# A change to a kernel

A Trainium2 kernel in Tile. Each change is traced through the code before it is run; then its result is given, and at the end why.

## The inputs

From the reference program:

~~~python
D_MODEL = 1024
BATCH = 1
SEQ = 512
DEPTH = 1
DEC_BATCH = 1
DEC_SEQ = 512
PAST_LEN = 128
MEM_LEN = 256
MLA_HEADS = 8
Q_LORA = 384
KV_LORA = 256
QK_NOPE = 64
QK_ROPE = 32
V_HEAD = 64
ROPE_THETA = 10000.0
Q_BLOCK = 128
RWKV_HEADS = 8
RWKV_HEAD = 64
RWKV_DIM = RWKV_HEADS * RWKV_HEAD
DECAY_LORA = 64
AAA_LORA = 64
GATE_LORA = 128
X_HEADS = 4
X_HEAD = 128
D_FF = 2816
N_BRANCH = 2
LN_EPS = 1e-5
RMS_EPS = 1e-6
GN_EPS = 64e-5
ALPHA = (2 * DEPTH) ** 0.25
BETA = (8 * DEPTH) ** -0.25
SEG_Q = Q_LORA
SEG_KV = KV_LORA + QK_ROPE
SEG_RWKV = 3 * RWKV_DIM + 2 * DECAY_LORA + AAA_LORA + GATE_LORA
SEG_GATE = N_BRANCH * D_MODEL
D_IN = SEG_Q + SEG_KV + SEG_RWKV + SEG_GATE
OFF_KV = SEG_Q
OFF_RWKV = OFF_KV + SEG_KV
OFF_GATE = OFF_RWKV + SEG_RWKV
R_WD = 3 * RWKV_DIM
R_AD = R_WD + 2 * DECAY_LORA
R_GD = R_AD + AAA_LORA
kernel_name = 'hybrid_mla_rwkv7_macaron_deepnorm_encoder'
~~~

The reference program's inputs, by name, type and shape:

~~~text
x_prompt: float32 [1, 512, 1024]
x_sample: float32 [1, 512, 1024]
mem_prompt: float32 [1, 256, 1024]
mem_sample: float32 [1, 256, 1024]
ln1_g: float32 [1, 1024]
ln1_b: float32 [1, 1024]
ffn1_wgu: float32 [1, 1024, 5632]
ffn1_wd: float32 [1, 2816, 1024]
w_in: float32 [1, 1024, 4576]
b_gate: float32 [1, 2048]
q_norm_g: float32 [1, 384]
w_uq: float32 [1, 384, 768]
kv_norm_g: float32 [1, 256]
w_ukv: float32 [1, 256, 1024]
p_mla: float32 [1, 512, 1024]
mu_prev: float32 [1, 1856]
mu_next: float32 [1, 1856]
w0: float32 [1, 2, 512]
w_up: float32 [1, 2, 64, 512]
a0: float32 [1, 512]
a_up: float32 [1, 64, 512]
g_up: float32 [1, 128, 512]
k_k: float32 [1, 512]
k_a: float32 [1, 512]
r_k: float32 [1, 8, 64]
lnx_g: float32 [1, 512]
lnx_b: float32 [1, 512]
p_rwkv: float32 [1, 512, 1024]
w_o: float32 [1, 1024, 1024]
ln2_g: float32 [1, 1024]
ln2_b: float32 [1, 1024]
mem_g: float32 [1, 1024]
mem_b: float32 [1, 1024]
w_cq: float32 [1, 1024, 512]
w_ckv: float32 [1, 1024, 1024]
w_co: float32 [1, 512, 1024]
ln3_g: float32 [1, 1024]
ln3_b: float32 [1, 1024]
ffn2_wgu: float32 [1, 1024, 5632]
ffn2_wd: float32 [1, 2816, 1024]
ln4_g: float32 [1, 1024]
ln4_b: float32 [1, 1024]
~~~

## The kernel

This version passes the check below. Parts that the changes do not touch are left out, as marked.

~~~python
import math
from contextlib import ExitStack
from itertools import chain
import numpy as np
import concourse.bass as bass
import concourse.tile as tile
from concourse import mybir
from concourse._compat import with_exitstack
F32 = mybir.dt.float32
F32R = mybir.dt.float32r
AF = mybir.ActivationFunctionType
ALU = mybir.AluOpType
AX = mybir.AxisListType
PSUM = bass.MemoryType.PSUM
DRAM = bass.MemoryType.DRAM
P = 128
T = 512
G = 2
D = 1024
KT = 8
NF = 22
CHUNKS = [4, 4, 4, 4, 3, 3]
H = 8
HP = 4
C = 64
NC = 8
MEM = 256
ALPHA = 2.0**0.25
LN_EPS = 1e-5
RMS_EPS = 1e-6
GN_EPS = 64e-5
DEC = math.exp(-0.5)
MLA_SCALE = 96.0**-0.5
X_SCALE = 128.0**-0.5
def ffn_blocks(gu, dn):
    out, f0 = [], 0
    for nf in CHUNKS:
        for f in range(f0, f0 + nf):
            out += [(gu, k, f) for k in range(KT)] + [(gu, k, NF + f) for k in range(KT)]
        out += [(dn, f, n) for n in range(KT) for f in range(f0, f0 + nf)]
        f0 += nf
    return out
def tiles_of(w, ns, ks):
    return [(w, k, n) for n in ns for k in range(ks)]
IN_X = 15
STREAM_A = (
# ... lines 47 to 55 left out
A_END = len(STREAM_A) // 8
A_FILL = A_END - 16
B_FILL = 12
STREAM_B = (
# ... lines 60 to 68 left out
VEC = {}
# ... lines 70 to 77 left out
NVEC = _at
class Stream:
    def __init__(self, nc, parts, per, low, ahead=0):
        self.nc, self.per, self.low, self.ahead, self.ready = nc, per, low, ahead, []
        self.loads = []
        for dram, lo, hi in parts:
            self.loads += [(dram, s, min(s + per, hi)) for s in range(lo, hi, per)]
        self.blk, self.cur, self.n, self.k = 8, None, 0, 0
    def use(self, *pools):
        self.pools = pools
        return self
    def next_slot(self):
        while len(self.ready) <= self.ahead and (self.loads or self.n):
            self.ready.append(self.load_slot())
        return self.ready.pop(0)
    def load_slot(self):
        nc = self.nc
        pool, raw_bufs, hl_bufs = self.pools[self.k % len(self.pools)]
        if self.n == 0:
            dram, lo, hi = self.loads.pop(0)
            self.raw = pool.tile([P, self.per, 1024], F32, name="wraw", tag="wraw", bufs=raw_bufs)
            nc.sync.dma_start(out=self.raw[:, : hi - lo], in_=dram[:, lo:hi])
            self.n, self.i = hi - lo, 0
        hl = pool.tile([P, 2, 1024], F32R, name="whl", tag="whl", bufs=hl_bufs)
        r = self.raw[:, self.i]
        nc.scalar.copy(hl[:, 0], r)
        self.low.tensor_tensor(out=hl[:, 1], in0=r, in1=hl[:, 0].bitcast(F32), op=ALU.subtract)
        self.i, self.n = self.i + 1, self.n - 1
        if self.n == 0:
            self.k += 1
        return hl
    def block(self):
        if self.blk == 8:
            self.cur, self.blk = self.next_slot(), 0
        b = self.blk
        self.blk += 1
        return self.cur[:, 0, b * P : (b + 1) * P], self.cur[:, 1, b * P : (b + 1) * P]
    def blocks(self, n):
        return [self.block() for _ in range(n)]
    def wide(self):
        assert self.blk in (4, 8)
        if self.blk == 8:
            self.cur, self.blk = self.next_slot(), 0
        b = self.blk
        self.blk += 4
        return self.cur[:, 0, b * P : (b + 4) * P], self.cur[:, 1, b * P : (b + 4) * P]
class Ctx:
    pass
def order(tc, inst, prev):
    if prev is not None:
        tc.add_manual_dep(
            inst.ins, prev.ins.name,
            mybir.DependencyInfo(mybir.DependencyClass.NoSync, mybir.DependencyReason.DATA),
            reason="groups of one bank in turn",
        )
    return inst
class Bank:
    BANKS = {"a": 4, "b": 2, "c": 2}
    def __init__(self, k, tag):
        self.k, self.t, self.last = k, k.ps.tile([P, 512], F32, name="ps", tag=tag, bufs=self.BANKS[tag]), None
    def mm(self, out, a, b, start=True, stop=True):
        k = self.k
        self.last = order(k.tc, k.nc.tensor.matmul(out, a, b, start=start, stop=stop), self.last)
        if k.in_order:
            k.pe_last = order(k.tc, self.last, k.pe_last)
    def tr(self, out, a, ident):
        self.last = order(self.k.tc, self.k.nc.tensor.transpose(out, a, ident), self.last)
    def prod_by(self, out, pairs, per):
        for i in range(0, len(pairs), per):
            self.prod(out, pairs[i : i + per], i == 0, i + per >= len(pairs))
            yield
    def prod(self, out, pairs, first=True, last=True):
        n = len(pairs)
        for i, ((ah, al), (bh, bl)) in enumerate(pairs):
            self.mm(out, ah, bh, start=first and i == 0, stop=False)
            self.mm(out, ah, bl, start=False, stop=False)
            self.mm(out, al, bh, start=False, stop=last and i == n - 1)
def split(nc, hi, lo, src, low=None):
    nc.scalar.copy(hi, src)
    (low or nc.vector).tensor_tensor(out=lo, in0=src, in1=hi.bitcast(F32), op=ALU.subtract)
class Acts:
    def __init__(self, pool, tag, bufs, kts, name):
        self.h, self.l = [], []
        for i in range((kts + 3) // 4):
            self.h.append(pool.tile([P, 4, T], F32R, name=f"{name}h{i}", tag=tag, bufs=bufs))
            self.l.append(pool.tile([P, 4, T], F32R, name=f"{name}l{i}", tag=tag, bufs=bufs))
    def hi(self, k):
        return self.h[k // 4][:, k % 4]
    def lo(self, k):
        return self.l[k // 4][:, k % 4]
    def pair(self, k):
        return self.hi(k), self.lo(k)
def rstd_of(k, sb, var, tag):
    nc = k.nc
    r = sb.tile([P, 2, var.shape[-1]], F32, name="rs", tag=f"rs_{tag}", bufs=2)
    nc.scalar.activation(out=r[:, 0], in_=var, func=AF.Sqrt)
    nc.vector.reciprocal(out=r[:, 0], in_=r[:, 0])
    nc.vector.tensor_tensor(out=r[:, 1], in0=r[:, 0], in1=r[:, 0], op=ALU.mult)
    nc.vector.tensor_tensor(out=r[:, 1], in0=r[:, 1], in1=var, op=ALU.mult)
    nc.vector.tensor_scalar(out=r[:, 1], in0=r[:, 1], scalar1=-0.5, scalar2=1.5, op0=ALU.mult, op1=ALU.add)
    nc.vector.tensor_tensor(out=var, in0=r[:, 0], in1=r[:, 1], op=ALU.mult)
def spread(k, cols):
    b = Bank(k, "c")
    for i in range(4):
        b.mm(b.t[:, i * P : (i + 1) * P], cols[:, i : i + 1].to_broadcast([P, P]), k.ident)
    return b.t
class Norm:
    def __init__(self, k, sb, y, g, b):
        self.k, self.sb, self.y, self.g, self.b = k, sb, y, g, b
        self.s1 = sb.tile([P, T], F32, name="ln_s1", tag="ln_s1", bufs=2)
        self.s2 = sb.tile([P, T], F32, name="ln_s2", tag="ln_s2", bufs=2)
    def add(self, n):
        nc, y = self.k.nc, self.y
        sq = self.s2 if n == 0 else self.sb.tile([P, T], F32, name="sq", tag="sq", bufs=1)
        nc.scalar.activation(out=sq, in_=y[:, n], func=AF.Square)
        if n == KT - 1:
            self.sq = sq
        elif n:
            nc.gpsimd.tensor_tensor(out=self.s1, in0=y[:, 0] if n == 1 else self.s1, in1=y[:, n], op=ALU.add)
            nc.vector.tensor_tensor(out=self.s2, in0=self.s2, in1=sq, op=ALU.add)
    def stats(self):
        k, nc, sb = self.k, self.k.nc, self.sb
        st = Bank(k, "c")
        for o, parts in ((0, (self.s1, self.y[:, KT - 1])), (4, (self.s2, self.sq))):
            for b in range(4):
                for i, t in enumerate(parts):
                    st.mm(st.t[:, o + b : o + b + 1], t[:, b * P : (b + 1) * P], k.mean, start=i == 0, stop=i == 1)
        m = sb.tile([P, 3, 4], F32, name="ln_m", tag="ln_m", bufs=2)
        mean, rstd, shift = m[:, 0], m[:, 1], m[:, 2]
        nc.vector.tensor_copy(m[:, 0:2], st.t[:, 0:8].rearrange("p (a b) -> p a b", b=4))
        nc.vector.scalar_tensor_tensor(out=shift, in0=mean, scalar=-1.0, in1=mean, op0=ALU.mult, op1=ALU.mult)
        nc.vector.scalar_tensor_tensor(
            out=rstd, in0=shift, scalar=LN_EPS / ALPHA**2, in1=rstd, op0=ALU.add, op1=ALU.add)
        rstd_of(k, sb, rstd, "ln")
        nc.vector.scalar_tensor_tensor(out=shift, in0=mean, scalar=-1.0, in1=rstd, op0=ALU.mult, op1=ALU.mult)
        self.r = spread(k, rstd)
        self.sh = sb.tile([P, T], F32, name="ln_sh", tag="ln_sh", bufs=2)
        nc.scalar.copy(self.sh, spread(k, shift))
    def apply(self, xs=None, after=None):
        k, nc, y = self.k, self.k.nc, self.y
        for n in range(KT):
            z = self.sb.tile([P, T], F32, name="z", tag="z", bufs=2)
            nc.vector.tensor_tensor(out=z, in0=y[:, n], in1=self.r, op=ALU.mult)
            (nc.vector if n % 4 == 0 else nc.gpsimd).tensor_tensor(out=z, in0=z, in1=self.sh, op=ALU.add)
            nc.scalar.activation(out=y[:, n], in_=z, func=AF.Identity, scale=k.v(self.g, n), bias=k.v(self.b, n))
            if xs is not None:
                split(nc, xs.hi(n), xs.lo(n), y[:, n])
            if after is not None:
                after(n)
def ffn(k, st, sb, hpool, htag, hbufs, xs, x32, norms, applied, beside=()):
    nc = k.nc
    for ci, nf in enumerate(CHUNKS):
        last = ci == len(CHUNKS) - 1
        hs = []
        for f0 in range(0, nf, 2):
            fs = range(f0, min(f0 + 2, nf))
            major = [[f] for f in fs] if f0 else [fs]
            for part in major:
                w = [(st.blocks(KT), st.blocks(KT)) for _ in part]
                h = [hpool.tile([P, 2, G, T], F32R, name="h", tag=htag, bufs=hbufs) for _ in part]
                for g in range(G):
                    xp = [xs[g].pair(i) for i in range(KT)]
                    for (gate, up), hf in zip(w, h):
                        pg, pu = Bank(k, "a"), Bank(k, "a")
                        pg.prod(pg.t, list(zip(gate, xp)))
                        pu.prod(pu.t, list(zip(up, xp)))
                        s = sb.tile([P, T], F32, name="s", tag="s", bufs=2)
                        nc.scalar.activation(out=s, in_=pg.t, func=AF.Silu)
                        nc.vector.tensor_tensor(out=s, in0=s, in1=pu.t, op=ALU.mult)
                        split(nc, hf[:, 0, g], hf[:, 1, g], s)
                hs += h
        next(iter(beside), None)
        down = st.blocks(KT * nf)
        def row(g, n):
            pd = Bank(k, "b")
            pd.prod(pd.t, [(down[n * nf + j], (hs[j][:, 0, g], hs[j][:, 1, g])) for j in range(nf)])
            y = x32[g][:, n]
            nc.vector.scalar_tensor_tensor(out=y, in0=pd.t, scalar=0.5 / ALPHA, in1=y, op0=ALU.mult, op1=ALU.add)
            if last:
                norms[g].add(n)
        if not last:
            for n in range(KT):
                for g in range(G):
                    row(g, n)
    finish(norms, row, applied)
def finish(norms, row, applied):
    for g in range(G):
        for n in range(KT):
            row(g, n)
        if g == 0:
            norms[0].stats()
    applied(0)
    norms[1].stats()
    applied(1)
@with_exitstack
def kernel_body(
    ctx: ExitStack,
    tc: tile.TileContext,
    x_t: bass.AP,
    mem: bass.AP,
    wa: bass.AP,
    wb: bass.AP,
# ... lines 280 to 283 left out
    rope: bass.AP,
    out_t: bass.AP,
):
    nc = tc.nc
    k = Ctx()
    k.tc, k.nc = tc, nc
    k.in_order, k.pe_last = False, None
    def pool(name, side="left", space=None):
        kw = {} if space is None else {"space": space}
        return tc.tile_pool(name=name, bufs=1, side=side, reuse_waits="tile", **kw)
    dr = ctx.enter_context(tc.tile_pool(name="scratch", bufs=1, space=DRAM))
    def scratch(name, shape):
        return dr.tile(shape, F32, name=name)
    d_x1 = [scratch(f"d_x1_{g}", [P, KT, T]) for g in range(G)]
    d_gate = [scratch(f"d_gate_{n}", [P, G, T]) for n in range(16)]
    d_rw = [[scratch(f"d_rw_{h}_{g}", [P, 6, T]) for g in range(G)] for h in range(HP)]
# ... lines 300 to 308 left out
    d_mt = scratch("d_mt", [P, KT, T])
# ... lines 310 to 312 left out
    cc = cp.tile([P, 3 * P + P + 2], F32, name="cc")
    k.ident = cc[:, 0:P]
    mask = [cc[:, P : 2 * P], cc[:, 2 * P : 3 * P]]
    blk = cc[:, 3 * P : 4 * P]
    blk2 = cc[:, 4 * P : 4 * P + 2]
    k.ones = cp.tile([P, 1], F32, name="ones")
    nc.vector.memset(k.ones, 1.0)
    k.mean = cp.tile([P, 1], F32, name="mean")
    nc.vector.memset(k.mean, 1.0 / D)
    vc = cp.tile([P, NVEC], F32, name="vc")
    nc.sync.dma_start(out=vc, in_=vec)
    def v(name, i=0, rows=slice(0, P)):
        return vc[rows, VEC[name][0] + i : VEC[name][0] + i + 1]
    def vall(name):
        return vc[:, VEC[name][0] : VEC[name][0] + VEC[name][1]]
    k.v = v
    c0 = cp.tile([P, 15], F32, name="c0")
    nc.vector.tensor_tensor(out=c0, in0=vall("mu_prev"), in1=vall("mu_next"), op=ALU.add)
    nc.vector.tensor_scalar(out=c0, in0=c0, scalar1=-1.0, scalar2=1.0, op0=ALU.mult, op1=ALU.add)
    def scaled(name, f):
        t = cp.tile([P, VEC[name][1]], F32, name=f"sc_{name}")
        nc.vector.tensor_scalar(out=t, in0=vall(name), scalar1=f, scalar2=None, op0=ALU.mult)
        return t
# ... lines 336 to 338 left out
    bon = cp.tile([P, HP, G, NC], F32, name="bon")
    rs = ExitStack()
    wpa = rs.enter_context(pool("wa", "right"))
    xpool = rs.enter_context(pool("xs", "right"))
    sa = Stream(nc, [(wa, 0, A_FILL)], 1, nc.vector).use((wpa, 2, 4))
    k.ps = ctx.enter_context(pool("banks", space=PSUM))
    with pool("f1") as fp:
        x32 = [fp.tile([P, KT, T], F32, name=f"x32_{g}", tag=f"x32_{g}") for g in range(G)]
        xs = []
        for g in range(G):
            a = Acts(xpool, "x", 8, KT, "x")
            sa.ready.append(sa.load_slot())
            for n in range(KT):
                if n % 2 == 0:
                    nc.sync.dma_start(out=x32[g][:, n : n + 2], in_=x_t[:, g, n : n + 2])
                split(nc, a.hi(n), a.lo(n), x32[g][:, n])
                if (g, n) in ((0, 3), (1, 0)):
                    sa.ready.append(sa.load_slot())
            xs.append(a)
        nc.sync.dma_start(out=cc, in_=cst)
        x1 = [None, None]
        norms = [Norm(k, fp, x32[g], "ln1_g", "ln1_b") for g in range(G)]
        def applied1(g):
            x1[g] = Acts(xpool, "x", 8, KT, "x")
            def store(m):
                if m % 2:
                    nc.sync.dma_start(out=d_x1[g][:, m - 1 : m + 1], in_=x32[g][:, m - 1 : m + 1])
            norms[g].apply(x1[g], store)
        ffn(k, sa, fp, fp, "h", 4, xs, x32, norms, applied1, memory_norm(k, fp, mem, d_mt))
    def gate_out(n, g, h, t):
        nc.scalar.activation(out=t, in_=h, func=AF.Tanh, scale=0.5, bias=hbg[:, n : n + 1])
        nc.sync.dma_start(out=d_gate[n][:, g], in_=t)
    with pool("p2") as sb:
        def tmp(tag, bufs):
            return sb.tile([P, T], F32, name=tag, tag=tag, bufs=bufs)
        def pair_tile(name, pool=sb):
            return pool.tile([P, 2, G, T], F32R, name=name, tag="pair", bufs=1)
        def low_rank(i, rows=P):
            raw = tmp("sq", 2)
            nc.sync.dma_start(out=raw[:rows], in_=lora[:rows, i])
            t = sb.tile([P, 2, T], F32R, name="lw", tag="lw", bufs=1)
            split(nc, t[:rows, 0], t[:rows, 1], raw[:rows])
            return t
        qtab = sb.tile([P, T], F32, name="qtab")
        nc.sync.dma_start(out=qtab, in_=rope)
        rmask = sb.tile([P, NC, C], F32, name="rmask")
# ... lines 385 to 387 left out
        def proj(w, g):
            b = Bank(k, "a")
            b.prod(b.t, list(zip(w, [x1[g].pair(i) for i in range(KT)])))
            return b.t
        def aux():
            return Bank(k, "b")
        def shifted(h, i, rows=P):
            t = tmp("sh", 3)
            nc.scalar.activation(out=t[:rows], in_=h[:rows], func=AF.Identity, scale=c0[:rows, i : i + 1])
            nc.vector.scalar_tensor_tensor(
                out=t[:rows, 1:T], in0=h[:rows, 0 : T - 1], scalar=v("mu_prev", i)[:rows], in1=t[:rows, 1:T],
                op0=ALU.mult, op1=ALU.add)
            nc.vector.scalar_tensor_tensor(
                out=t[:rows, 0 : T - 1], in0=h[:rows, 1:T], scalar=v("mu_next", i)[:rows], in1=t[:rows, 0 : T - 1],
                op0=ALU.mult, op1=ALU.add)
            return t
        with pool("p2c") as sc:
            def compressed(n, gname):
                w = [sa.blocks(KT) for _ in range(n)]
                s2, cs = [], [[], []]
                for g in range(G):
                    s2.append(sc.tile([P, T], F32, name="s2", tag="s2", bufs=2))
                    for i in range(n):
                        t = sc.tile([P, T], F32, name="c32", tag="c32", bufs=6)
# ... lines 412 to 417 left out
                def rest():
                    prs = [sc.tile([P, 2, G, T], F32R, name="cx", tag="cx", bufs=3) for _ in range(n)]
                    for g in range(G):
# ... lines 421 to 423 left out
                        m = sc.tile([P, 4], F32, name="rms", tag="rms", bufs=2)
# ... lines 425 to 513 left out
        with pool("mla") as sm:
            gen = mla(k, sm, d_q, d_k, d_kr, d_vm, d_o)
            def attend(n):
                for _ in range(n):
                    next(gen, None)
            lw = low_rank(1, 64)
            for h in range(HP):
# ... lines 521 to 523 left out
                for g in range(G):
# ... lines 525 to 534 left out
                    m = sb.tile([P, 8], F32, name="kkn", tag="kkn", bufs=2)
                    nc.vector.tensor_scalar(out=m, in0=b.t[:, 0:8], scalar1=1e-24, scalar2=None, op0=ALU.max)
                    rstd_of(k, sb, m, "kk")
                    b = Bank(k, "b")
                    mw = tmp("u", 1)
                    nc.vector.tensor_copy(mw.rearrange("p (a v) -> p a v", v=C), m.unsqueeze(2).to_broadcast([P, 8, C]))
                    for i in range(4):
                        b.mm(b.t[:, i * P : i * P + P], mw[:, i * P : i * P + P], k.ident)
# ... lines 543 to 556 left out
                    attend(3)
                w = sa.blocks(KT)
                for g in range(G):
                    r = shifted(proj(w, g), 4 + 3 * h)
                    nc.sync.dma_start(out=d_rw[h][g][:, 0], in_=r)
                    q = tmp("sq", 2)
                    nc.vector.scalar_tensor_tensor(out=q, in0=r, scalar=v("r_k", h), in1=kp[g], op0=ALU.mult, op1=ALU.mult)
                    b = Bank(k, "b")
                    for e in range(2):
                        rows, to = slice(64 * e, 64 * e + 64), slice(64 - 64 * e, 128 - 64 * e)
                        for c in range(NC):
                            b.mm(b.t[to, c : c + 1], q[rows, c * C : c * C + C], k.ones[rows])
                    nc.vector.tensor_copy(bon[:, h, g], b.t[:, 0:NC])
                    attend(3)
                w = sa.blocks(KT)
                for g in range(G):
                    t = shifted(proj(w, g), 5 + 3 * h)
                    tr = tmp("sq", 2)
                    nc.scalar.copy(tr, t[:, ::-1])
                    for d, src in ((0, t), (1, tr)):
                        b = aux()
                        for e in range(2):
                            rows, to = slice(64 * e, 64 * e + 64), slice(64 - 64 * e, 128 - 64 * e)
                            for c in range(NC):
                                b.mm(b.t[to, c * C : c * C + C], src[rows, c * C : c * C + C], k.ident[rows, rows])
                        vt = tmp("st", 2)
                        (nc.scalar.copy if d else nc.vector.tensor_copy)(vt, b.t)
                        nc.sync.dma_start(out=d_v[h][g][:, d], in_=vt)
                    attend(3)
# ... lines 586 to 590 left out
    def load_split(sb, src, lows=(nc.gpsimd,)):
        x = Acts(sb, "x", 4, KT, "x")
        for n in range(KT):
            t = sb.tile([P, T], F32, name="t", tag="t", bufs=2)
            nc.sync.dma_start(out=t, in_=src[:, n])
            split(nc, x.hi(n), x.lo(n), t, lows[n % len(lows)])
        return x
    def gate_work(g):
        with pool("gx", "right") as sb:
            x = load_split(sb, d_x1[g], (nc.gpsimd,) if g else (nc.gpsimd, nc.vector))
            yield
            for n in range(16):
                b = Bank(k, "a")
                yield from b.prod_by(b.t, list(zip(sf.blocks(KT), [x.pair(i) for i in range(KT)])), 2)
                gate_out(n, g, b.t, sb.tile([P, T], F32, name="t", tag="t", bufs=2))
    def memory_work():
        with pool("mk", "right") as sb:
            yield from memory(k, sb, sf, load_split(sb, d_mt), d_xk, d_xv)
    def mla_work():
        with pool("pm", "right") as sb:
            os_ = []
            for g in range(G):
                a = Acts(sb, "o", 4, 4, "o")
                for h in range(HP):
                    t = sb.tile([P, T], F32, name="ot", tag="ot", bufs=2)
# ... lines 616 to 619 left out
            for n in range(KT):
                w = sf.blocks(4)
                gt = sb.tile([P, G, T], F32, name="gt", tag="gt", bufs=1)
# ... lines 623 to 631 left out
        rec.beside = chain(gate_work(0), gate_work(1), memory_work(), mla_work())
# ... lines 633 to 641 left out
    sbs = Stream(nc, [(wb, B_FILL, len(STREAM_B) // 8)], 1, nc.vector).use((wpf, 2, 2))
    sb = ctx.enter_context(pool("tail"))
    def tmp(tag):
        return sb.tile([P, T], F32, name=tag, tag=tag, bufs=2)
    x32 = [sb.tile([P, KT, T], F32, name=f"x32_{g}", tag=f"x32_{g}") for g in range(G)]
    def acts(kts, name):
        return Acts(sb, "xs", 12, kts, name)
    def norms_of(i):
        return [Norm(k, sb, x32[g], f"ln{i}_g", f"ln{i}_b") for g in range(G)]
    ys = []
# ... lines 652 to 659 left out
    with pool("mixin", "right") as sm:
        for n in range(KT):
            w = sbs.blocks(4)
            gt = sm.tile([P, G, T], F32, name="gt", tag="gt", bufs=6)
            at = sm.tile([P, G, T], F32, name="at", tag="gt", bufs=6)
# ... lines 665 to 677 left out
    sbs.use((wpf, 2, 2), (wpb, 2, 2))
    def sum_row(norm, g, n, b, f):
        y = x32[g][:, n]
        nc.vector.scalar_tensor_tensor(out=y, in0=b.t, scalar=f, in1=y, op0=ALU.mult, op1=ALU.add)
        norm.add(n)
    norms = norms_of(2)
    w = []
    def mix_row(g, n):
        b = Bank(k, "a")
        b.prod(b.t, list(zip(w[n], [mix[g].pair(i) for i in range(KT)])))
        sum_row(norms[g], g, n, b, 0.5 / ALPHA)
# ... lines 689 to 703 left out
    def queries(g):
        for h in range(4):
            b = Bank(k, "a")
            yield from b.prod_by(b.t, list(zip(w[h], [x2[g].pair(i) for i in range(KT)])), 2)
            split(nc, qs[g].hi(h), qs[g].lo(h), b.t)
    def memory_of(g):
        kv = [sb.tile([P, 2, 4, MEM], F32R, name=n, tag="xs", bufs=12) for n in ("xk", "xv")]
        for i in range(2):
            t = tmp("z")
            nc.sync.dma_start(out=t, in_=d_xk[:, 2 * i : 2 * i + 2, g * MEM : g * MEM + MEM])
            t = t.rearrange("p (h t) -> p h t", t=MEM)
            split(nc, kv[0][:, 0, 2 * i : 2 * i + 2], kv[0][:, 1, 2 * i : 2 * i + 2], t)
            t = tmp("z")
            nc.sync.dma_start(out=t, in_=d_xv[2 * g + i])
            t = t.rearrange("p (h t) -> p h t", t=MEM)
            split(nc, kv[1][:, 0, 2 * i : 2 * i + 2], kv[1][:, 1, 2 * i : 2 * i + 2], t)
        return kv
    def attend(g):
        kx, vx = kvs[g]
        vx = vx.rearrange("p a (b h) (i c) -> p a b (h i) c", b=2, c=P)
        def scores(h, qb):
            qh, ql = qs[g].pair(h)
            cols = slice(qb * P, qb * P + P)
            b = Bank(k, "b")
            b.prod(b.t[:, 0:MEM], [((qh[:, cols], ql[:, cols]), (kx[:, 0, h], kx[:, 1, h]))])
            return softmax(k, sb, b.t[:, 0:MEM], X_SCALE)
        todo = [(h, qb) for h in range(4) for qb in range(4)]
        pr = scores(*todo[0])
        for i, (h, qb) in enumerate(todo):
            yield
            nxt = scores(*todo[i + 1]) if i < 15 else None
            if qb % 2 == 0:
                pt = sb.tile([P, 2, 2, MEM], F32R, name="xpt", tag="xpt", bufs=1)
            b = Bank(k, "c")
            for kb in range(2):
                b.tr(b.t[:, kb * P : kb * P + P], pr[:, kb * P : kb * P + P], k.ident)
            cols = slice(qb % 2 * P, qb % 2 * P + P)
            split(nc, pt[:, 0, :, cols], pt[:, 1, :, cols], b.t[:, 0:MEM].rearrange("p (a b) -> p a b", b=P))
            if qb % 2:
                b = Bank(k, "a")
                o = b.t[:, 0:MEM]
                b.prod(o, [((vx[:, 0, kb, h], vx[:, 1, kb, h]), (pt[:, 0, kb], pt[:, 1, kb])) for kb in range(2)])
                cols = slice((qb - 1) * P, (qb + 1) * P)
                split(nc, xo[g].hi(h)[:, cols], xo[g].lo(h)[:, cols], o)
            pr = nxt
    def out_rows(g):
        for n in range(KT):
            b = Bank(k, "a")
            yield from b.prod_by(b.t, list(zip(w[n], [xo[g].pair(i) for i in range(4)])), 2)
            sum_row(norms[g], g, n, b, 1.0 / ALPHA)
    def both(a, b):
        for _ in a:
            next(b, None)
        for _ in b:
            pass
# ... lines 759 to 767 left out
    norms = norms_of(3)
    both(attend(1), out_rows(0))
    norms[0].stats()
    for _ in out_rows(1):
        pass
    x3 = [None, None]
    for g in range(G):
        if g:
            norms[g].stats()
        x3[g] = acts(KT, "x")
        norms[g].apply(x3[g])
    norms = norms_of(4)
    def applied2(g):
        norms[g].apply(None, lambda m: nc.sync.dma_start(out=out_t[:, g, m], in_=x32[g][:, m]))
    ffn(k, sbs, sb, sb, "xs", 12, x3, x32, norms, applied2)
def softmax(k, sb, s, scale):
    nc = k.nc
    n = s.shape[-1]
    st = sb.tile([P, 4], F32, name="sm_s", tag="sm_s", bufs=4)
    pr = sb.tile([P, n], F32, name="sm_p", tag="sm_p", bufs=2)
    nc.vector.reduce_max(out=st[:, 0:1], in_=s, axis=AX.X)
    nc.vector.tensor_scalar(out=st[:, 1:2], in0=st[:, 0:1], scalar1=-scale, scalar2=None, op0=ALU.mult)
    nc.scalar.activation(out=pr, in_=s, func=AF.Exp, scale=scale, bias=st[:, 1:2], accum_out=st[:, 2:3])
    nc.vector.reciprocal(out=st[:, 3:4], in_=st[:, 2:3])
    nc.vector.tensor_scalar(out=pr, in0=pr, scalar1=st[:, 3:4], scalar2=None, op0=ALU.mult)
    return pr
def mla(k, sb, d_q, d_k, d_kr, d_vm, d_o):
    nc = k.nc
    for g in range(G):
        for h in range(H):
            vm = sb.tile([P, 4, C], F32, name="vm", tag="vm", bufs=1)
            nc.sync.dma_start(out=vm, in_=d_vm[g][:, :, h * C : h * C + C])
            vhl = sb.tile([P, 2, 4, C], F32R, name="vhl", tag="vhl", bufs=2)
            split(nc, vhl[:, 0], vhl[:, 1], vm)
            q32 = sb.tile([P, T], F32, name="q32", tag="q32", bufs=1)
            nc.sync.dma_start(out=q32, in_=d_q[h][g])
            k32 = sb.tile([P, T], F32, name="k32", tag="k32", bufs=1)
# ... lines 805 to 807 left out
            qp = sb.tile([P, 2, T], F32R, name="qp", tag="qp", bufs=2)
            kp = sb.tile([P, 2, T], F32R, name="kp", tag="kp", bufs=2)
            split(nc, qp[:, 0], qp[:, 1], q32)
            split(nc, kp[:, 0], kp[:, 1], k32)
            pt = sb.tile([P, 2, 4, T], F32R, name="pt", tag="pt", bufs=1)
            def scores(qb):
                cols = slice(qb * P, qb * P + P)
                b = Bank(k, "c")
                b.prod(b.t, [((qp[:, 0, cols], qp[:, 1, cols]), (kp[:, 0], kp[:, 1]))])
                return softmax(k, sb, b.t, MLA_SCALE)
            prs = {0: scores(0)}
            for qb in range(4):
                yield
                if qb < 3:
                    prs[qb + 1] = scores(qb + 1)
                cols = slice(qb * P, qb * P + P)
                b = Bank(k, "c")
                for kb in range(4):
                    b.tr(b.t[:, kb * P : kb * P + P], prs[qb][:, kb * P : kb * P + P], k.ident)
                split(nc, pt[:, 0, :, cols], pt[:, 1, :, cols], b.t.rearrange("p (a b) -> p a b", b=P))
            b = Bank(k, "c")
            b.prod(b.t[0:64], [((vhl[:, 0, kb], vhl[:, 1, kb]), (pt[:, 0, kb], pt[:, 1, kb])) for kb in range(4)])
            o = sb.tile([64, T], F32, name="o", tag="o", bufs=1)
            nc.scalar.copy(o, b.t[0:64])
            nc.sync.dma_start(out=d_o[h // 2][g][e : e + 64], in_=o)
def memory_norm(k, sb, mem, d_mt):
    nc = k.nc
    for j in range(4):
        z = sb.tile([P, D], F32, name="mem", tag="mem", bufs=1)
        nc.sync.dma_start(out=z, in_=mem[:, j])
        st = sb.tile([P, 2, 6], F32, name="bst", tag="bst", bufs=2)
        for i in range(2):
            nc.vector.bn_stats(out=st[:, i], in_=z[:, i * T : i * T + T])
        ag = sb.tile([P, 4], F32, name="bag", tag="bag", bufs=2)
        nc.vector.bn_aggr(out=ag[:, 0:2], in_=st)
        nc.vector.tensor_scalar(out=ag[:, 1:2], in0=ag[:, 1:2], scalar1=LN_EPS, scalar2=None, op0=ALU.add)
        rstd_of(k, sb, ag[:, 1:2], "m")
        nc.vector.tensor_scalar(
            out=z, in0=z, scalar1=ag[:, 0:1], scalar2=ag[:, 1:2], op0=ALU.subtract, op1=ALU.mult)
        for i in range(2):
            b = Bank(k, "c")
            t = sb.tile([P, 4, P], F32, name="mt", tag="mt", bufs=2)
            for q in range(4):
                b.tr(b.t[:, q * P : q * P + P], z[:, (4 * i + q) * P : (4 * i + q + 1) * P], k.ident)
                nc.scalar.activation(
                    out=t[:, q], in_=b.t[:, q * P : q * P + P], func=AF.Identity,
                    scale=k.v("mem_g", 4 * i + q), bias=k.v("mem_b", 4 * i + q))
            nc.sync.dma_start(out=d_mt[:, 4 * i : 4 * i + 4, j * P : j * P + P], in_=t)
        yield
def memory(k, sb, sbs, m, d_xk, d_xv):
    nc = k.nc
    yield
    for h in range(4):
        w = sbs.blocks(KT)
        b = Bank(k, "a")
        yield from b.prod_by(b.t, list(zip(w, [m.pair(i) for i in range(KT)])), 2)
        t = sb.tile([P, T], F32, name="xk", tag="t", bufs=2)
# ... lines 865 to 874 left out
    for j in range(4):
        t = sb.tile([P, T], F32, name="xv", tag="t", bufs=2)
        nc.scalar.copy(t, bs[j].t)
        nc.sync.dma_start(out=d_xv[j], in_=t)
class Recurrence:
    UP = (slice(0, 64), slice(64, 128))
    def __init__(self, k, sb, lnx, bon, mask, d_rw, d_v, d_g, d_y):
        self.k, self.sb, self.bon, self.mask = k, sb, bon, mask
        self.due = 0
        self.d_rw, self.d_v, self.d_g, self.d_y = d_rw, d_v, d_g, d_y
        nc = k.nc
        self.pp = [sb.tile([P, NC, C + 1], F32, name=f"pp{d}", tag=f"pp{d}") for d in range(2)]
        nc.vector.memset(self.pp[0][:, :, 0:1], 1.0)
        nc.vector.memset(self.pp[1][:, :, C : C + 1], 1.0)
        self.lx = sb.tile([P, 2, HP, C], F32, name="lx")
        nc.sync.dma_start(out=self.lx, in_=lnx)
    def fill(self, n=1):
        self.due += n
        while self.due > 0.99:
            self.due -= 1
            next(self.beside, None)
    def bank(self, tag):
        return Bank(self.k, tag)
    def t4(self, name):
        return self.sb.tile([P, 1024], F32, name=name, tag="t4", bufs=3)
    def front(self, h):
        k, sb, nc, UP = self.k, self.sb, self.k.nc, self.UP
        self.phi = phi = sb.tile([P, 2, 32, P], F32, name="phi", tag="phi")
        self.pcs = pcs = sb.tile([P, NC, G, 2], F32, name="pcs", tag="pcs", bufs=2)
        self.uv = uv = sb.tile([P, 2, 2, G, NC, C], F32, name="uv", tag="uv")
        self.bt = bt = sb.tile([P, 2, 32, C], F32, name="bt", tag="bt")
# ... lines 906 to 912 left out
        for g in range(G):
            ld = sb.tile([P, 6, T], F32, name="ld", tag="ld", bufs=1)
            nc.sync.dma_start(out=ld, in_=self.d_rw[h][g])
            a = sb.tile([P, 2, NC, 2, C], F32, name="ar", tag=f"ar{g}")
            b = sb.tile([P, 2, NC, 3, C], F32, name="bk", tag="bk")
            r, nk, bb, kk = (ld[:, i].rearrange("p (c t) -> p c t", t=C) for i in range(4))
            for d in range(2):
# ... lines 920 to 926 left out
                ip = sb.tile([P, NC, C], F32, name="ip", tag="ip", bufs=1)
# ... lines 928 to 963 left out
    def inverse(self, h, beside):
        nc, phi, t4 = self.k.nc, self.phi, self.t4
        def diag(q):
            t0 = 32 * (q % 2)
            return phi[32 * q : 32 * q + 32, q // 2, :, t0 : t0 + 32].rearrange("p j t -> p t j")
        def rows(w, q, by="t s"):
            x = w[32 * q : 32 * q + 32].rearrange("p (t s) -> p t s", s=32)
            return x if by == "t s" else x.rearrange("p t s -> p s t")
# ... lines 972 to 977 left out
        for i in range(1, 31):
            if i < 30:
                tm = self.sb.tile([P, 256], F32, name="tm", tag="tm", bufs=2)
# ... lines 981 to 1013 left out
    def chunks(self, h, beside):
        k, sb, nc, UP = self.k, self.sb, self.k.nc, self.UP
        phi, uv, bt, ar, pcs = self.phi, self.uv, self.bt, self.ar, self.pcs
        y = sb.tile([P, NC, G, C], F32, name="y", tag="y", bufs=2)
        dg = [(d, g) for d in range(2) for g in range(G)]
        s = None
        def wide(t):
            return t[:, 0 : 4 * C].rearrange("p (a b) -> p a b", b=C)
        k.in_order, k.pe_last = True, None
        def each():
            return [(e, x, d, g, (g * 2 + d) * 8) for e in range(2) for x, (d, g) in enumerate(dg)]
        def given(i):
            p = self.bank("b")
            for e, x, d, g, j in each():
                p.mm(p.t[UP[e], x * C : x * C + C], phi[:, e, j + i, 0:C], uv[:, d, e, g, i], x == 0, i == 0 and x == 3)
            return p
        pg = given(0)
        for i in range(NC):
# ... lines 1032 to 1034 left out
            gs = sb.tile([P, 4, C], F32, name="gs", tag="gs", bufs=1)
# ... lines 1036 to 1046 left out
            if i < NC - 1:
# ... lines 1048 to 1050 left out
                sn = sb.tile([P, 4, C], F32, name="sn", tag="sn", bufs=2)
# ... lines 1052 to 1077 left out
        k.in_order = False
        self.y = y
    def sums(self, h):
        k, sb, nc, UP = self.k, self.sb, self.k.nc, self.UP
# ... lines 1082 to 1092 left out
        m = sb.tile([P, 3, G, NC], F32, name="gm", tag="gm", bufs=1)
        nc.vector.reduce_sum(out=m[:, 0], in_=y, axis=AX.X)
        sq = self.t4("sq").rearrange("p (g c v) -> p g c v", g=G, v=C)
# ... lines 1096 to 1104 left out
        row = lambda i: self.lx[:, i, h].unsqueeze(1).to_broadcast([P, 16, C])
# ... lines 1106 to 1116 left out
    def out(self, h):
        k, sb, nc, UP, z = self.k, self.sb, self.k.nc, self.UP, self.z
        for g in range(G):
            p = self.bank("c")
            for e in range(2):
                for c in range(NC):
                    p.mm(p.t[UP[e], c * C : c * C + C], z[UP[1 - e], g, c], k.ident[UP[1 - e], UP[1 - e]])
            t = sb.tile([P, T], F32, name="yo", tag="yo", bufs=1)
            nc.scalar.copy(t, p.t)
            nc.sync.dma_start(out=self.d_y[h][g], in_=t)
def _cols(n, w, pad=P):
    return w[:, n]
# ... lines 1129 to 1148 left out
def _stream(w, plan):
    blocks = [w[n][a * P : a * P + P, b * P : b * P + P] for n, a, b in plan]
    return np.ascontiguousarray(np.stack(blocks, 1).reshape(P, len(plan) // 8, 1024))
def _vectors(i):
    out = np.zeros((P, NVEC), np.float32)
    def put(name, a):
        a = a.reshape(-1, P).T
        o, n = VEC[name]
        assert a.shape[1] == n, (name, a.shape)
        out[:, o : o + n] = a
# ... lines 1159 to 1163 left out
        parts = [m[1536:1664], m[1728:1856], np.concatenate([m[1664:1728], np.zeros(64, np.float32)])]
# ... lines 1165 to 1174 left out
    same = np.arange(P)[:, None] // C == np.arange(P)[None, :] // C
# ... lines 1176 to 1206 left out
def kernel(**inputs):
# ... lines 1208 to 1212 left out
    for name, a in layout(inputs).items():
        arrays[f"in_{name}_dram"] = a
        args.append(nc.dram_tensor(f"in_{name}_dram", a.shape, mybir.dt.from_np(a.dtype), kind="ExternalInput").ap())
    args.append(nc.dram_tensor("out_0_dram", (P, G, KT, T), F32, kind="ExternalOutput").ap())
# ... lines 1217 to 1222 left out
~~~

## The check

Each version is built for the chip and then run in the instruction-level simulator with its race detector on. The run must end, and the outputs must be finite and agree with the reference within bounds. A version can fail by a data race, a semaphore race, a deadlock, NaN or inf, wrong values, a read of memory that it has not written, or a refusal by the build. The simulator fills memory that was never written with NaN and refuses most reads of bytes that still belong to an earlier tile. Tile gives a tile its slot at its first write; tiles of one tag take their slots in the order in which the code first writes them, while other ready work may be reordered; a deadlock over slots is found when the kernel is built. The race detector takes semaphore waits and drains, with what follows from them, as order. Queue order serves between TensorE's matmuls and transposes, except in the row-tile case below; on another engine it does not order a compute instruction's write after an earlier compute instruction's read, whatever the distance. It also counts as data races, when nothing orders them, two engines on one PSUM bank and 32-partition quadrant, reads included; two matmuls from different row tiles of one tiling mode into one bank and quadrant; and two Pool instructions in which different Q7 cores both read or both write the same 16 partitions, the cores being counted from each operand's start partition. A wait on an engine's compute instruction covers its earlier compute instructions. Most reads of SBUF or PSUM bytes last written under another tensor's name are refused, padding included.

## Change 1, to the kernel above

~~~diff
--- before.py
+++ after.py
@@ -30,6 +30,7 @@
 RMS_EPS = 1e-6
 GN_EPS = 64e-5
 DEC = math.exp(-0.5)
+WHOLE = [(g, slice(0, T)) for g in range(G)]
 MLA_SCALE = 96.0**-0.5
 X_SCALE = 128.0**-0.5
 def ffn_blocks(gu, dn):
@@ -155,6 +156,13 @@
 def split(nc, hi, lo, src, low=None):
     nc.scalar.copy(hi, src)
     (low or nc.vector).tensor_tensor(out=lo, in0=src, in1=hi.bitcast(F32), op=ALU.subtract)
+def crossed(b, k, src):
+    lo, up = slice(0, 64), slice(64, 128)
+    b.mm(b.t[up, 0:C], src(0, 0, 1), k.ident[lo, lo])
+    for c in range(1, NC):
+        b.tr(b.t[:, c * C : c * C + C], src(0, c - 1, c + 1), k.ident[lo, lo])
+    for c in range(NC):
+        b.tr(b.t[lo, c * C : c * C + C], src(1, c, c + 1), k.ident[up, up])
 class Acts:
     def __init__(self, pool, tag, bufs, kts, name):
         self.h, self.l = [], []
@@ -178,17 +186,20 @@
     nc.vector.tensor_tensor(out=var, in0=r[:, 0], in1=r[:, 1], op=ALU.mult)
 def spread(k, cols):
     b = Bank(k, "c")
-    for i in range(4):
-        b.mm(b.t[:, i * P : (i + 1) * P], cols[:, i : i + 1].to_broadcast([P, P]), k.ident)
-    return b.t
+    n = cols.shape[-1]
+    for i in range(n):
+        b.tr(b.t[:, i * P : (i + 1) * P], cols[:, i : i + 1].to_broadcast([P, P]), k.ident)
+    return b.t[:, 0 : n * P]
 class Norm:
-    def __init__(self, k, sb, y, g, b):
-        self.k, self.sb, self.y, self.g, self.b = k, sb, y, g, b
-        self.s1 = sb.tile([P, T], F32, name="ln_s1", tag="ln_s1", bufs=2)
-        self.s2 = sb.tile([P, T], F32, name="ln_s2", tag="ln_s2", bufs=2)
+    def __init__(self, k, sb, y, g, b, tok=slice(0, T)):
+        self.k, self.sb, self.y, self.g, self.b, self.tok = k, sb, y[:, :, tok], g, b, tok
+        self.w = tok.stop - tok.start
+        self.s1, self.s2 = self.tile("ln_s1", 2), self.tile("ln_s2", 2)
+    def tile(self, tag, bufs):
+        return self.sb.tile([P, T], F32, name=tag, tag=tag, bufs=bufs)[:, 0 : self.w]
     def add(self, n):
         nc, y = self.k.nc, self.y
-        sq = self.s2 if n == 0 else self.sb.tile([P, T], F32, name="sq", tag="sq", bufs=1)
+        sq = self.s2 if n == 0 else self.tile("sq", 1)
         nc.scalar.activation(out=sq, in_=y[:, n], func=AF.Square)
         if n == KT - 1:
             self.sq = sq
@@ -196,35 +207,35 @@
             nc.gpsimd.tensor_tensor(out=self.s1, in0=y[:, 0] if n == 1 else self.s1, in1=y[:, n], op=ALU.add)
             nc.vector.tensor_tensor(out=self.s2, in0=self.s2, in1=sq, op=ALU.add)
     def stats(self):
-        k, nc, sb = self.k, self.k.nc, self.sb
+        k, nc, sb, nb = self.k, self.k.nc, self.sb, self.w // P
         st = Bank(k, "c")
-        for o, parts in ((0, (self.s1, self.y[:, KT - 1])), (4, (self.s2, self.sq))):
-            for b in range(4):
+        for o, parts in ((0, (self.s1, self.y[:, KT - 1])), (nb, (self.s2, self.sq))):
+            for b in range(nb):
                 for i, t in enumerate(parts):
                     st.mm(st.t[:, o + b : o + b + 1], t[:, b * P : (b + 1) * P], k.mean, start=i == 0, stop=i == 1)
-        m = sb.tile([P, 3, 4], F32, name="ln_m", tag="ln_m", bufs=2)
+        m = sb.tile([P, 3, 4], F32, name="ln_m", tag="ln_m", bufs=2)[:, :, 0:nb]
         mean, rstd, shift = m[:, 0], m[:, 1], m[:, 2]
-        nc.vector.tensor_copy(m[:, 0:2], st.t[:, 0:8].rearrange("p (a b) -> p a b", b=4))
+        nc.vector.tensor_copy(m[:, 0:2], st.t[:, 0 : 2 * nb].rearrange("p (a b) -> p a b", b=nb))
         nc.vector.scalar_tensor_tensor(out=shift, in0=mean, scalar=-1.0, in1=mean, op0=ALU.mult, op1=ALU.mult)
         nc.vector.scalar_tensor_tensor(
             out=rstd, in0=shift, scalar=LN_EPS / ALPHA**2, in1=rstd, op0=ALU.add, op1=ALU.add)
         rstd_of(k, sb, rstd, "ln")
         nc.vector.scalar_tensor_tensor(out=shift, in0=mean, scalar=-1.0, in1=rstd, op0=ALU.mult, op1=ALU.mult)
         self.r = spread(k, rstd)
-        self.sh = sb.tile([P, T], F32, name="ln_sh", tag="ln_sh", bufs=2)
+        self.sh = self.tile("ln_sh", 2)
         nc.scalar.copy(self.sh, spread(k, shift))
     def apply(self, xs=None, after=None):
         k, nc, y = self.k, self.k.nc, self.y
         for n in range(KT):
-            z = self.sb.tile([P, T], F32, name="z", tag="z", bufs=2)
+            z = self.tile("z", k.z_bufs)
             nc.vector.tensor_tensor(out=z, in0=y[:, n], in1=self.r, op=ALU.mult)
             (nc.vector if n % 4 == 0 else nc.gpsimd).tensor_tensor(out=z, in0=z, in1=self.sh, op=ALU.add)
             nc.scalar.activation(out=y[:, n], in_=z, func=AF.Identity, scale=k.v(self.g, n), bias=k.v(self.b, n))
             if xs is not None:
-                split(nc, xs.hi(n), xs.lo(n), y[:, n])
+                split(nc, xs.hi(n)[:, self.tok], xs.lo(n)[:, self.tok], y[:, n])
             if after is not None:
                 after(n)
-def ffn(k, st, sb, hpool, htag, hbufs, xs, x32, norms, applied, beside=()):
+def ffn(k, st, sb, hpool, htag, hbufs, xs, x32, norm_of, parts, applied, beside=()):
     nc = k.nc
     for ci, nf in enumerate(CHUNKS):
         last = ci == len(CHUNKS) - 1
@@ -248,27 +259,27 @@
                 hs += h
         next(iter(beside), None)
         down = st.blocks(KT * nf)
-        def row(g, n):
+        def row(g, n, tok=slice(0, T)):
             pd = Bank(k, "b")
-            pd.prod(pd.t, [(down[n * nf + j], (hs[j][:, 0, g], hs[j][:, 1, g])) for j in range(nf)])
-            y = x32[g][:, n]
-            nc.vector.scalar_tensor_tensor(out=y, in0=pd.t, scalar=0.5 / ALPHA, in1=y, op0=ALU.mult, op1=ALU.add)
-            if last:
-                norms[g].add(n)
+            o, y = pd.t[:, tok], x32[g][:, n, tok]
+            pd.prod(o, [(down[n * nf + j], (hs[j][:, 0, g, tok], hs[j][:, 1, g, tok])) for j in range(nf)])
+            nc.vector.scalar_tensor_tensor(out=y, in0=o, scalar=0.5 / ALPHA, in1=y, op0=ALU.mult, op1=ALU.add)
         if not last:
             for n in range(KT):
                 for g in range(G):
                     row(g, n)
-    finish(norms, row, applied)
-def finish(norms, row, applied):
-    for g in range(G):
+    norms = []
+    for g, tok in parts:
+        norms.append((g, norm_of(g, tok)))
         for n in range(KT):
-            row(g, n)
-        if g == 0:
-            norms[0].stats()
-    applied(0)
-    norms[1].stats()
-    applied(1)
+            row(g, n, tok)
+            norms[-1][1].add(n)
+        if len(norms) < len(parts):
+            norms[-1][1].stats()
+    for i, (g, norm) in enumerate(norms):
+        if i == len(parts) - 1:
+            norm.stats()
+        applied(g, norm)
 @with_exitstack
 def kernel_body(
     ctx: ExitStack,
@@ -287,7 +298,7 @@
     nc = tc.nc
     k = Ctx()
     k.tc, k.nc = tc, nc
-    k.in_order, k.pe_last = False, None
+    k.in_order, k.pe_last, k.z_bufs = False, None, 2
     def pool(name, side="left", space=None):
         kw = {} if space is None else {"space": space}
         return tc.tile_pool(name=name, bufs=1, side=side, reuse_waits="tile", **kw)
@@ -356,15 +367,15 @@
                     sa.ready.append(sa.load_slot())
             xs.append(a)
         nc.sync.dma_start(out=cc, in_=cst)
-        x1 = [None, None]
-        norms = [Norm(k, fp, x32[g], "ln1_g", "ln1_b") for g in range(G)]
-        def applied1(g):
-            x1[g] = Acts(xpool, "x", 8, KT, "x")
+        x1 = [Acts(xpool, "x", 8, KT, "x") for g in range(G)]
+        def norm1(g, tok):
+            return Norm(k, fp, x32[g], "ln1_g", "ln1_b", tok)
+        def applied1(g, norm):
             def store(m):
                 if m % 2:
-                    nc.sync.dma_start(out=d_x1[g][:, m - 1 : m + 1], in_=x32[g][:, m - 1 : m + 1])
-            norms[g].apply(x1[g], store)
-        ffn(k, sa, fp, fp, "h", 4, xs, x32, norms, applied1, memory_norm(k, fp, mem, d_mt))
+                    nc.sync.dma_start(out=d_x1[g][:, m - 1 : m + 1, norm.tok], in_=norm.y[:, m - 1 : m + 1])
+            norm.apply(x1[g], store)
+        ffn(k, sa, fp, fp, "h", 4, xs, x32, norm1, WHOLE, applied1, memory_norm(k, fp, mem, d_mt))
     def gate_out(n, g, h, t):
         nc.scalar.activation(out=t, in_=h, func=AF.Tanh, scale=0.5, bias=hbg[:, n : n + 1])
         nc.sync.dma_start(out=d_gate[n][:, g], in_=t)
@@ -539,7 +550,7 @@
                     mw = tmp("u", 1)
                     nc.vector.tensor_copy(mw.rearrange("p (a v) -> p a v", v=C), m.unsqueeze(2).to_broadcast([P, 8, C]))
                     for i in range(4):
-                        b.mm(b.t[:, i * P : i * P + P], mw[:, i * P : i * P + P], k.ident)
+                        b.tr(b.t[:, i * P : i * P + P], mw[:, i * P : i * P + P], k.ident)
                     nr = tmp("nr", 2)
                     nc.vector.scalar_tensor_tensor(
                         out=nr, in0=ks, scalar=nkk_c[:, h : h + 1], in1=b.t, op0=ALU.mult, op1=ALU.mult)
@@ -562,11 +573,12 @@
                     q = tmp("sq", 2)
                     nc.vector.scalar_tensor_tensor(out=q, in0=r, scalar=v("r_k", h), in1=kp[g], op0=ALU.mult, op1=ALU.mult)
                     b = Bank(k, "b")
+                    for i in range(4):
+                        b.mm(b.t[:, 2 * i : 2 * i + 2], q[:, i * P : i * P + P], blk2)
                     for e in range(2):
-                        rows, to = slice(64 * e, 64 * e + 64), slice(64 - 64 * e, 128 - 64 * e)
-                        for c in range(NC):
-                            b.mm(b.t[to, c : c + 1], q[rows, c * C : c * C + C], k.ones[rows])
-                    nc.vector.tensor_copy(bon[:, h, g], b.t[:, 0:NC])
+                        to = slice(64 - 64 * e, 128 - 64 * e)
+                        for c, rows in enumerate((slice(0, 64), slice(64, 128))):
+                            nc.vector.tensor_copy(bon[to, h, g, c:NC:2], b.t[rows, e:8:2])
                     attend(3)
                 w = sa.blocks(KT)
                 for g in range(G):
@@ -575,10 +587,7 @@
                     nc.scalar.copy(tr, t[:, ::-1])
                     for d, src in ((0, t), (1, tr)):
                         b = aux()
-                        for e in range(2):
-                            rows, to = slice(64 * e, 64 * e + 64), slice(64 - 64 * e, 128 - 64 * e)
-                            for c in range(NC):
-                                b.mm(b.t[to, c * C : c * C + C], src[rows, c * C : c * C + C], k.ident[rows, rows])
+                        crossed(b, k, lambda e, c0, c1: src[64 * e : 64 * e + 64, c0 * C : c1 * C])
                         vt = tmp("st", 2)
                         (nc.scalar.copy if d else nc.vector.tensor_copy)(vt, b.t)
                         nc.sync.dma_start(out=d_v[h][g][:, d], in_=vt)
@@ -776,10 +785,11 @@
             norms[g].stats()
         x3[g] = acts(KT, "x")
         norms[g].apply(x3[g])
-    norms = norms_of(4)
-    def applied2(g):
-        norms[g].apply(None, lambda m: nc.sync.dma_start(out=out_t[:, g, m], in_=x32[g][:, m]))
-    ffn(k, sbs, sb, sb, "xs", 12, x3, x32, norms, applied2)
+    def norm4(g, tok):
+        return Norm(k, sb, x32[g], "ln4_g", "ln4_b", tok)
+    def applied4(g, norm):
+        norm.apply(None, lambda m: nc.sync.dma_start(out=out_t[:, g, m, norm.tok], in_=norm.y[:, m]))
+    ffn(k, sbs, sb, sb, "xs", 12, x3, x32, norm4, WHOLE[:1] + [(1, slice(0, T // 2)), (1, slice(T // 2, T))], applied4)
 def softmax(k, sb, s, scale):
     nc = k.nc
     n = s.shape[-1]
@@ -797,8 +807,8 @@
         for h in range(H):
             vm = sb.tile([P, 4, C], F32, name="vm", tag="vm", bufs=1)
             nc.sync.dma_start(out=vm, in_=d_vm[g][:, :, h * C : h * C + C])
-            vhl = sb.tile([P, 2, 4, C], F32R, name="vhl", tag="vhl", bufs=2)
-            split(nc, vhl[:, 0], vhl[:, 1], vm)
+            vhl = sb.tile([P, 4, 2, C], F32R, name="vhl", tag="vhl", bufs=2)
+            split(nc, vhl[:, :, 0], vhl[:, :, 1], vm)
             q32 = sb.tile([P, T], F32, name="q32", tag="q32", bufs=1)
             nc.sync.dma_start(out=q32, in_=d_q[h][g])
             k32 = sb.tile([P, T], F32, name="k32", tag="k32", bufs=1)
@@ -826,9 +836,15 @@
                     b.tr(b.t[:, kb * P : kb * P + P], prs[qb][:, kb * P : kb * P + P], k.ident)
                 split(nc, pt[:, 0, :, cols], pt[:, 1, :, cols], b.t.rearrange("p (a b) -> p a b", b=P))
             b = Bank(k, "c")
-            b.prod(b.t[0:64], [((vhl[:, 0, kb], vhl[:, 1, kb]), (pt[:, 0, kb], pt[:, 1, kb])) for kb in range(4)])
+            for kb in range(4):
+                if kb:
+                    b.mm(b.t[0:64], vhl[:, kb, 0], pt[:, 1, kb], False, False)
+                b.mm(b.t, vhl[:, kb].rearrange("p a v -> p (a v)"), pt[:, 0, kb], kb == 0, kb == 3)
+                if kb == 0:
+                    b.mm(b.t[0:64], vhl[:, kb, 0], pt[:, 1, kb], False, False)
             o = sb.tile([64, T], F32, name="o", tag="o", bufs=1)
-            nc.scalar.copy(o, b.t[0:64])
+            nc.scalar.copy(o, b.t[64:128])
+            nc.vector.tensor_tensor(out=o, in0=b.t[0:64], in1=o, op=ALU.add)
             nc.sync.dma_start(out=d_o[h // 2][g][e : e + 64], in_=o)
 def memory_norm(k, sb, mem, d_mt):
     nc = k.nc
@@ -1118,9 +1134,7 @@
         k, sb, nc, UP, z = self.k, self.sb, self.k.nc, self.UP, self.z
         for g in range(G):
             p = self.bank("c")
-            for e in range(2):
-                for c in range(NC):
-                    p.mm(p.t[UP[e], c * C : c * C + C], z[UP[1 - e], g, c], k.ident[UP[1 - e], UP[1 - e]])
+            crossed(p, k, lambda e, c0, c1: z[UP[e], g, c0:c1].rearrange("p c v -> p (c v)"))
             t = sb.tile([P, T], F32, name="yo", tag="yo", bufs=1)
             nc.scalar.copy(t, p.t)
             nc.sync.dma_start(out=self.d_y[h][g], in_=t)
~~~

### Trace

1. The hunks, in order.
- `WHOLE`: two parts, (0, 0:512) and (1, 0:512).
- `crossed`: one matmul and 15 transposes into one PSUM bank.
- `spread`: `mm` becomes `tr`, with n column blocks.
- `Norm`: token slice `tok`; tags `ln_s1`, `ln_s2`, `sq`, `ln_sh`, `z` are sliced to width w, `ln_m` to nb columns.
- `ffn`: norms are built per part; every `stats` but the last runs before any `applied`. Touches tags "b" and "c".
- `k.z_bufs = 2`.
- First ffn: `x1` (tag "x", 8 bufs) is declared before `ffn`.
- `mw` block: `mm` becomes `tr`, bank "b".
- `bon`: four matmuls with `blk2`, then four strided copies.
- `d_v` block: uses `crossed`, bank "b".
- Last ffn: three parts, (0, 0:512), (1, 0:256), (1, 256:512).
- `mla`: `vhl` becomes [P,4,2,C]; the hi and lo halves of V are stacked as 128 output partitions; the two halves are added afterwards.
- `Recurrence.out`: uses `crossed`, bank "c".

2. Tag "x" in the first ffn. `xs` holds 2 groups × 4 tiles = 8 slots. `x1` is now declared earlier, but a slot is taken at first write, which is the `split` inside `norm.apply`. The last readers of `xs` are the gate and up products of chunk 5, which precede all `row` calls of that chunk. The slots are free by then, so the early declaration adds no wait.

3. First ffn with `WHOLE`. The order written is rows of g0, `stats` 0, rows of g1, `applied(0)`, `stats` 1, `applied(1)`. The uses of tag "c" (2 bufs) are: st0 in slot A, r0 in slot B, sh0 in A, freed by `nc.scalar.copy(self.sh, ...)`. Then st1 takes A and r1 needs a free slot. r0 is released by `apply` 0, which needs nothing from norm 1, and st1 is released by its `tensor_copy`. r1 takes A, and sh1 takes B once `apply` 0 ends. No cycle forms.

4. Last ffn, three parts, tag "c" with `BANKS["c"] = 2`. The condition `len(norms) < len(parts)` holds for 1 < 3 and 2 < 3, so the written order is:
rows p0, stats0, rows p1, stats1, rows p2, apply0, apply1, stats2, apply2.
`self.r = spread(k, rstd)` stays in PSUM until the last `in1=self.r` in `apply`. The "c" tiles in first-write order:
- st0: slot A, freed after `tensor_copy`.
- r0: one slot, held until apply0 ends.
- sh0: the other slot, freed by the copy.
- st1: that free slot, freed after `tensor_copy`.
- r1: that slot, held until apply1 ends.
- sh1: both slots are held, by r0 and r1.
So sh1's transposes must wait for apply0 or apply1. apply1 reads `self.sh` of norm 1, which is copied from sh1, so apply1 cannot end first. Only apply0 can free a slot. In code order apply0 comes later than stats1. Can it be moved ahead?

5. What apply0 needs. It reads `y`, r0 and `self.sh` of norm 0, all ready after stats0. It writes `z = self.tile("z", 2)`. Tiles of one tag are first written in code order. Between stats1 and apply0 no other "z" tile is written; the last ones before belong to `norms[g].apply(x3[g])`, long finished. It writes `y[:, n]` of `x32[0]` in place and sends DMAs to `out_t`. It takes no "c" tile. Ready work may be reordered, so apply0 runs ahead, frees r0, and sh1 takes the slot. The "c" chain for sh1 is broken by reordering.

6. Do other tags tie apply0 to sh1? 
- `ln_sh` (2 bufs): sh0 and sh1 fit; sh2 waits for apply0.
- `ln_s1`, `ln_s2` (2 bufs): norm 2's tiles need norm 0's, released by the `st.mm` calls in stats0.
- `sq` (1 buf): norm 1's last `sq` is read by `st.mm` of stats1 into st1, which had a slot; norm 2's squares follow.
- `ln_m` and `rs_ln` (2 bufs): m1 is held until sh1, m2 takes m0's slot.
- Rows p2 use tag "b", and apply0 does not depend on them.
Then st2 needs a slot while r1 and sh1 are live; sh1 is freed by its copy, and st2, then r2, take that slot. sh2 waits for apply1, which needs only sh1's copy and "z" after apply0. Every wait resolves, given the stated reordering.

7. `Norm` shapes for w = 256: nb = 2, st columns 0,1 for the mean and 2,3 for squares. Each group is `start=True` then `start=False` on its own column, back to back, so a later start clears only finished groups. `m[:, :, 0:2]` is fully written. `row` writes `pd.t[:, 256:512]` with `start` on its first matmul. No unwritten column is read.

8. `crossed`, values. `tr` writes src transposed. For c in 1..7, `src(0, c-1, c+1)` is [64, 128], giving [128, 64]: partitions 0:64 hold chunk c-1, partitions 64:128 hold chunk c of the low rows. The old code put `src[lo, chunk c]` transposed on partitions 64:128 at columns c·64, which matches; c = 0 is covered by the `mm`. The last loop overwrites partitions 0:64 with `src[up, chunk c]` transposed for c = 0..7. All 512 columns on 128 partitions are written. `out` has the same mapping, `UP[e]` from `UP[1-e]`.

9. `crossed`, row tiles. The middle loop reads partitions 0:64, K = 64, and writes 128 partitions of the bank: row tile 0, tile 64×128. The last loop reads partitions 64:128 and writes partitions 0:64: row tile 64, tile 64×64. Both write quadrants 0 and 1 of one bank, which the old code avoided. The Trainium skill, "PSUM — Partial Sum Buffer", states that writes from different row tiles of one tiling mode collide in a bank and quadrant. Here the two shapes differ, 64×128 against 64×64. The only 64×64 write from row tile 0 is the first `mm`, on quadrants 2 and 3, disjoint from the last loop. The check's rule names one tiling mode, so the pair falls outside it if the mode follows the shapes; `order` adds only a NoSync edge. This stays the open risk.

10. `spread` and `mw` transposes: fp32 [128,128] SBUF input, fp32 PSUM output. `col.to_broadcast` transposed gives out[a, t] = col[t], as the matmul did. The stride-0 input is a new operand for `transpose`; the Trainium skill does not say whether it is accepted.

11. `bon`. `b.t[p, 2i+e]` sums q over head half e at token i·128+p, which is chunk 2i + p//64. `bon[to, h, g, c:NC:2]` takes `b.t[rows, e:8:2]`, four elements each, chunks c, c+2, c+4, c+6. `to` matches the old mapping. The contents of `blk2` come from `_constants`, left out; `cc` is written by `dma_start(out=cc, in_=cst)`.

12. `mla`. At kb = 0 the 128-partition matmul starts the group over all four quadrants; every later one has `start=False`. Partitions 0:64 collect vh·ph + vh·pl, partitions 64:128 collect vl·ph. All have K = 128, one row tile. The ScalarE copy reads quadrants 2,3; the add has one PSUM input and waits on `o`.

13. Weighing. No printed line gives a certain fault. The three-part "c" pressure closes by reordering apply0. The riskiest new access is the last loop of `crossed` on quadrants 0 and 1; it is closed by the 128-partition output `b.t[:, c * C : c * C + C]`, which puts the earlier writes in another tile shape. A race report there ranks first, a slot deadlock or refused transpose next. A pass is forecast.

Verdict before the run: it passes the check (chance of passing: 60 in 100).

### Result

The version failed with a data race.

~~~text
PsumBankConflict: PSUM bank conflict (core 0): PE WRITE(ps_6520) and the earlier PE WRITE(ps_6520) both use PSUM bank 6, partitions 0-31, and nothing orders them: the earlier instruction is PE instruction #4191 and engine PE is only synchronized with PE instructions through #4168. PSUM collision: two Tensor Engine matmuls from different row tiles (stationary operands at SBUF partitions 0 and 64, tiling mode 64x128) write the same PSUM bank quadrant (partitions 0-127 and 0-63) without ordering. The PE array runs different row tiles of one tiling mode concurrently; on trn2 this is NRT error 1004 (PSUM_COLLISION) at 4 or more fp32 columns per matmul and silently wrong sums at 1-2 columns.
Prior Instruction I-6528 :  PE Matmult out=[dt.float32@ps_6520_set+448:[[512, 128], [1, 64]]] in=[dt.float32@cc_154_set:[[514, 64], [1, 64]], dt.float32@sh_6514_set+384:[[512, 64], [1, 128]]] start_tensor_calc=True stop_tensor_calc=True is_transpose=True tile_size=(64, 128) tile_position=(0, 0) 
Current Instruction I-6529 :  PE Matmult out=[dt.float32@ps_6520_set:[[512, 64], [1, 64]]] in=[dt.float32@cc_154_set+32960:[[514, 64], [1, 64]], dt.float32@sh_6514_set+32768:[[512, 64], [1, 64]]] start_tensor_calc=True stop_tensor_calc=True is_transpose=True tile_size=(64, 64) tile_position=(64, 0) 
~~~

## Trying a fix

Step 9 saw this pair but let the shapes excuse it. The message counts both transposes in tiling mode 64x128, though I-6529 shows tile_size (64, 64). In `crossed`, called with `sh_6514`, I-6528 is c = 7 of the middle loop: row tile 0, partitions 0-127, columns 448:512. I-6529 is c = 0 of the last loop: row tile 64, partitions 0-63, columns 0:64. Disjoint columns do not help: bank 6 and partitions 0-31 are shared, and `order` adds no wait. The wide `b.tr` line set it off. A repair must keep row tile 0 off partitions 0:64. Writing only `up` with the original `mm` does that without a second bank; mending `crossed` also mends `Recurrence.out`.

~~~diff
--- before.py
+++ after.py
@@ -159,7 +159,6 @@
 def crossed(b, k, src):
     lo, up = slice(0, 64), slice(64, 128)
-    b.mm(b.t[up, 0:C], src(0, 0, 1), k.ident[lo, lo])
-    for c in range(1, NC):
-        b.tr(b.t[:, c * C : c * C + C], src(0, c - 1, c + 1), k.ident[lo, lo])
+    for c in range(NC):
+        b.mm(b.t[up, c * C : c * C + C], src(0, c, c + 1), k.ident[lo, lo])
     for c in range(NC):
         b.tr(b.t[lo, c * C : c * C + C], src(1, c, c + 1), k.ident[up, up])
~~~

Row tile 0 now writes only partitions 64:128 and row tile 64 only 0:64, the disjoint quadrants of the passing kernel. All eight column blocks are still written on both halves, and the eight transposes into `lo` stay. No bank or tile is added, and the build already settled the slots of this version. Remaining risk: a later fault hidden by the first, in `bon`, the stacked `vhl` sums or the split last norm. That seems small. Chance of passing: 85 in 100.

The patched version passed the check.

The run confirms that writing only `up` from row tile 0 removes the reported conflict; the patched version was not run on a chip. It cures the fault by disjoint quadrants, with no added wait. It gives up the seven wide transposes, now `mm` calls; `Recurrence.out` is mended through `crossed`. "A repair must keep row tile 0 off partitions 0:64" is too strong: a second bank could also separate the writes.

## Why change 1 failed

The rule comes from the message: row tiles of one tiling mode run concurrently, so queue order does not separate their writes to one bank and quadrant. Before the change, `to` and `UP[e]` gave each row tile its own quadrants. If the chip treats the pair as one mode, as the message states, 64 columns exceed its threshold of 4 and give error 1004; not run on a chip.

The trace in hindsight. Step 9 found the pair and the shared quadrants 0 and 1, then excused them: "the pair falls outside it if the mode follows the shapes". It left unchecked whether 64×128 and 64×64 count as different modes; the message counts both as mode 64x128. The PSUM page it cites also quotes AWS without the qualifier: different row tiles cannot access one bank at once, and software must synchronise them. The code showed no such synchronisation, only the NoSync edge that the step itself noted.

Step 13 then turned the "if" into a fact: "it is closed by the 128-partition output". That output puts row tile 0 on partitions 0-63 and so opens the conflict. Its "No printed line gives a certain fault" is false for the same reason: the wide `b.tr` line gives one.

The second suspicion, the tag "c" pressure of steps 4 to 6, lies in lines that the patch leaves alone, and the patched version passed with them.

To carry over. When a change makes TensorE writes from different row tiles (stationary operands that start at different partitions, here 0 and 64) land in one PSUM bank, list the quadrants each one writes; within one tiling mode, an overlap with only queue order or a NoSync edge is a conflict. The different output widths here (128 against 64 partitions) did not make two modes.
